# A change to a kernel

A Trainium2 kernel in Tile for eight cores. Each change is traced through the code before it is run; then its result is given, and at the end why.

## The inputs

From the reference program:

~~~python
D_MODEL = 2048
BATCH = 1
SEQ = 256
DEPTH = 1
GRID_W = 64
CTX_LEN = 256
N_MIXERS = 4
ALPHA = (2.0 * DEPTH) ** 0.25
BETA = (8.0 * DEPTH) ** -0.25
Q_BLOCK = 128
ROPE_THETA = 10000.0
LN_EPS = 1e-6
RMS_EPS = 1e-6
N_MOD = 6
HEAD_DIM = 128
GQA_HEADS = D_MODEL // HEAD_DIM
GQA_KV_HEADS = GQA_HEADS // 4
GQA_GROUP = GQA_HEADS // GQA_KV_HEADS
GQA_QKV = (GQA_HEADS + 2 * GQA_KV_HEADS) * HEAD_DIM
DIFF_HEADS = D_MODEL // (2 * HEAD_DIM)
POOL_WINDOWS = (2, 4, 8, 16)
POOL_GROUP = D_MODEL // len(POOL_WINDOWS)
N_GROUPS = 4
EXPERTS_PER_GROUP = 4
N_EXPERTS = N_GROUPS * EXPERTS_PER_GROUP
TOP_K = 2
EXPERT_FF = 3 * D_MODEL // 8
kernel_name = "hybrid_interleaved_diffusion_trunk"
_drawn_inputs = setup_float32
def setup_float32(seed: int = 0) -> dict:
    key = jax.random.key(0)
    ks = iter(jax.random.split(key, 32))
    d, L = D_MODEL, DEPTH
    nA, nB, nC, nD = _n_uses(0), _n_uses(1), _n_uses(2), _n_uses(3)
    def nrm(shape, std):
        return jax.random.normal(next(ks), shape, jnp.float32) * std
    return {
        'x': nrm((BATCH, SEQ, d), 1.0),
        'c': nrm((BATCH, d), 1.0),
        'ctx': nrm((BATCH, CTX_LEN, d), 1.0),
        'c_ctx': nrm((d,), 1.0),
        'mod_w': nrm((L, d, N_MOD * d), 0.5 * d ** -0.5),
        'mod_b': nrm((L, N_MOD * d), 0.02),
        'ln_g': 1.0 + nrm((L, 2, d), 0.05),
        'ln_b': nrm((L, 2, d), 0.02),
        'rt_grp_w': nrm((L, d, N_GROUPS), d ** -0.5),
        'rt_grp_b': nrm((L, N_GROUPS), 0.01),
        'rt_exp_w': nrm((L, d, N_EXPERTS), d ** -0.5),
        'rt_exp_b': nrm((L, N_EXPERTS), 0.01),
        'ex_w_gate': nrm((L, N_EXPERTS, d, EXPERT_FF), d ** -0.5),
        'ex_w_up': nrm((L, N_EXPERTS, d, EXPERT_FF), d ** -0.5),
        'ex_w_down': nrm((L, N_EXPERTS, EXPERT_FF, d), BETA * EXPERT_FF ** -0.5),
        'conv_in_w': nrm((nA, d, 3 * d), d ** -0.5),
        'conv_w': nrm((nA, 3, d), 3 ** -0.5),
        'conv_out_w': nrm((nA, d, d), BETA * d ** -0.5),
        'pool_w': nrm((nB, len(POOL_WINDOWS), POOL_GROUP, POOL_GROUP), BETA * POOL_GROUP ** -0.5),
        'pool_scale': 1.0 + nrm((nB, d), 0.1),
        'gqa_qkv_w': nrm((nC, d, GQA_QKV), d ** -0.5),
        'gqa_qk_norm': 1.0 + nrm((nC, 2, HEAD_DIM), 0.05),
        'gqa_out_w': nrm((nC, GQA_HEADS * HEAD_DIM, d), BETA * d ** -0.5),
        'diff_qkv_w': nrm((nD, d, 3 * d), d ** -0.5),
        'diff_lambda': nrm((nD, 4, HEAD_DIM), 0.1),
        'diff_subln': 1.0 + nrm((nD, 2 * HEAD_DIM), 0.05),
        'diff_out_w': nrm((nD, d, d), BETA * d ** -0.5),
    }
def setup_float32(seed=0):
    import zlib
    import numpy as np
    out = dict(_drawn_inputs(seed))
    spreads = {}
    factors = {'mod_b': 3.306, 'rt_grp_b': 64.0, 'rt_exp_b': 46.954}
    for name, (base, spread) in spreads.items():
        noise = np.random.default_rng([zlib.crc32(name.encode()), seed]).standard_normal(out[name].shape)
        drawn = base * np.exp(spread * noise) if base else spread * noise
        out[name] = __import__('jax').numpy.asarray(drawn.astype(out[name].dtype))
    for name, factor in factors.items():
        out[name] = (out[name] * factor).astype(out[name].dtype)
    return out
def setup_inputs():
    return {k: jnp.asarray(v).astype(jnp.bfloat16) for k, v in setup_float32(0).items()}
~~~

## The kernel

This version passes the check below. Parts that the changes do not touch are left out, as marked.

~~~python
from concourse import bass, mybir
ALPHA = 2.0 ** 0.25
EPS = 1e-6
ACT = mybir.ActivationFunctionType
ALU = mybir.AluOpType
AX = mybir.AxisListType
BF = mybir.dt.bfloat16
F32 = mybir.dt.float32
U32 = mybir.dt.uint32
CORES = ("core_a", "core_b", "hbm")
G = [list(range(8))]
KB = 1024
E = mybir.EngineType
ENG = (E.PE, E.DVE, E.Activation, E.Pool, E.SP)
def input_shard_spec():
    return {
        "c": (None, CORES),
        "mod_w": (None, CORES, None),
        "conv_w": (None, None, CORES),
        "conv_out_w": (None, CORES, None),
        "ex_w_gate": (None, CORES, None, None),
        "ex_w_up": (None, CORES, None, None),
        "ex_w_down": (None, CORES, None, None),
    }
def kernel(tc, ins, outs):
    nc = tc.nc
    out = outs[0]
    with (
        tc.sbuf_pool(name="big", bufs=1) as big,
        tc.sbuf_pool(name="sb", bufs=1) as sb,
        tc.psum_pool(name="ps", bufs=1) as psp,
        tc.manual_schedule(engines=set(ENG)),
    ):
        last = []
        def follow(d, before):
            tc.add_manual_dep(
                d.ins,
                before.ins.name,
                mybir.DependencyInfo(mybir.DependencyClass.Sync, mybir.DependencyReason.DATA),
                reason="pace",
            )
        def load(dst, src, after=()):
            n = dst.shape[1] // 2
            for h in (slice(0, n), slice(n, 2 * n)):
                d = nc.sync.dma_start(out=dst[:, h], in_=src[:, h])
                if len(last) >= 3:
                    follow(d, last[-3])
                for i in after:
                    follow(d, i)
                after = ()
                last.append(d)
        def at(name, shape, dt, kb):
            return big.tile(shape, dt, name=name, offset=int(kb * KB))
        allp_a = sb.tile([128, 8, 32], F32, name="allp_a")
        allp_b = sb.tile([128, 8, 32], F32, name="allp_b")
        allp_d = sb.tile([128, 8, 16], F32, name="allp_d")
        allp_c = sb.tile([128, 8, 16], F32, name="allp_c")
        recvb = sb.tile([128, 8, 16, 32], BF, name="recvb")
        h2a = sb.tile([128, 2, 2048], BF, name="h2a")
        comba = sb.tile([128, 2, 16], F32, name="comba")
        hgy = sb.tile([128, 8, 512], BF, name="hgy")
        send = sb.tile([128, 8, 16, 32], BF, name="send")
        x_sb = at("x_sb", [128, 2, 2048], BF, 0)
        m01 = [at(f"m01_{a}", [128, 4096], BF, 8 + 8 * a) for a in range(2)]
        win = [at(f"win{i}", [128, 16, 256], BF, 24 + 8 * i) for i in range(3)]
        wout = at("wout", [128, 2, 2048], BF, 136)
        rtg = at("rtg", [16, 128, 4], BF, 72)
        rte = at("rte", [16, 128, 16], BF, 73)
        gc = [at(f"gc{h}", [128, 256], F32, 80 + h) for h in range(2)]
        u = [at(f"u{h}", [128, 258], F32, 82 + 1.5 * h) for h in range(2)]
        y = at("y", [128, 2, 256], BF, 85)
        mrest = {i: at(f"m{i}", [128, 2, 2048], BF, kb) for i, kb in ((2, 144), (3, 152), (4, 72), (5, 80))}
        xT = at("xT", [128, 4096], BF, 48)
        hT = at("hT", [128, 4096], BF, 56)
        z1 = at("z1", [128, 16, 32], F32, 64)
        xn1 = at("xn1", [128, 16, 32], F32, 66)
        tmp1 = at("tmp1", [128, 16, 32], F32, 68)
        zz1 = at("zz1", [128, 16, 64], BF, 70)
        xTv = xT[:].rearrange("p (d t) -> p d t", d=16)
        hTv = hT[:].rearrange("p (d t) -> p d t", d=16)
        wg, wu, wd = {}, {}, {}
        for e, base in ((0, 88), (1, 0)):
            for f in range(3):
                wg[e, f] = at(f"wg{e}{f}", [128, 16, 256], BF, base + 16 * f)
                wu[e, f] = at(f"wu{e}{f}", [128, 16, 256], BF, base + 16 * f + 8)
            for q in range(4):
                wd[e, q] = at(f"wd{e}{q}", [128, 6, 512], BF, base + 48 + 6 * q)
        diag_g = at("diag_g", [128, 16, 128], BF, 72)
        Rr = at("Rr", [128, 2048], BF, 76)
        yg0 = at("yg0", [128, 2048], BF, 80)
        yg1 = [at(f"yg1_{i}", [128, 512], BF, 84 + i) for i in range(2)]
        acts = [at(f"act{f}", [128, 128], BF, 86 + 0.25 * f) for f in range(6)]
        rows1 = sb.tile([128, 128], BF, name="rows1")
        rows2 = sb.tile([128, 128], BF, name="rows2")
# ... lines 95 to 103 left out
        rtb = sb.tile([1, 20], BF, name="rtb")
# ... lines 105 to 109 left out
        pid_sp = nc.sync.partition_id()
        def load_win(i):
            load(
                win[i][:],
                ins["conv_in_w"][0, :, bass.ds(pid_sp * 256 + i * 2048, 256)].rearrange("(a p) f -> p a f", p=128),
            )
        def load_mod(i):
            load(mrest[i][:], ins["mod_w"][0, :, i * 2048 : (i + 1) * 2048].rearrange("(a p) f -> p a f", p=128))
        def load_g(e, f, after=()):
            load(wg[e, f][:], ins["ex_w_gate"][0, e, :, f * 256 : (f + 1) * 256].rearrange("(a p) f -> p a f", p=128), after)
        def load_u(e, f, after=()):
            load(wu[e, f][:], ins["ex_w_up"][0, e, :, f * 256 : (f + 1) * 256].rearrange("(a p) f -> p a f", p=128), after)
        def load_gu(e, f, after=()):
            load_g(e, f, after)
            load_u(e, f)
        def load_d(e, q):
            load(wd[e, q][:], ins["ex_w_down"][0, e, :, q * 512 : (q + 1) * 512].rearrange("(a p) f -> p a f", p=128))
        load_win(1)
# ... lines 128 to 132 left out
        ident = sb.tile([128, 128], BF, name="ident")
        upper = sb.tile([128, 128], BF, name="upper")
        ones = sb.tile([128, 128], BF, name="ones")
# ... lines 136 to 142 left out
        dmask = sb.tile([128, 32], F32, name="dmask")
        nc.vector.tensor_reduce(out=dmask[:], in_=ident[:].rearrange("p (q t) -> p t q", q=4), axis=AX.X, op=ALU.add)
        mean_w = sb.tile([128, 128], BF, name="mean_w")
        nc.vector.memset(mean_w[:], 1.0 / 2048)
        iota = sb.tile([128, 128], F32, name="iota")
        nc.gpsimd.iota(iota[:], pattern=[[1, 128]], base=0, channel_multiplier=0, allow_small_or_imprecise_dtypes=True)
        epst = sb.tile([128, 1], F32, name="epst")
        nc.gpsimd.memset(epst[:], EPS / ALPHA**2)
        junk = sb.tile([128, 4], F32, name="junk")
        pid_v = nc.vector.partition_id()
        pt = psp.tile([128, 128], BF, name="pt", tag="p0")
        nc.tensor.transpose(pt[:], rows1[:], ident[:])
        cols1 = sb.tile([128, 128], F32, name="cols1")
        nc.vector.tensor_copy(cols1[:], pt[:])
        s_act = sb.tile([128, 2], BF, name="s_act")
        nc.scalar.activation(s_act[:], cols1[:, 96:98], ACT.Silu)
        pt2 = psp.tile([128, 128], BF, name="pt2", tag="p1")
        nc.tensor.transpose(pt2[:], rows2[:], ident[:])
        cols2 = sb.tile([128, 128], F32, name="cols2")
# ... lines 162 to 167 left out
        ) as cc:
            sems = list(cc.sems)
            def gemv(ps, col, lhs):
                for a in range(2):
                    nc.tensor.matmul(ps[:, col : col + 1], lhsT=lhs(a), rhs=s_act[:, a : a + 1], start=(a == 0), stop=(a == 1))
            def scatter(src, dst, d0, d1):
                recv = sems.pop()
                inc = cc.remote_dma_broadcast_einops(
                    dst[:, :, d0:d1, :].rearrange("p r d t -> p r (d t)"),
                    src[:, :, d0:d1, :].rearrange("p r d t -> p r (d t)"),
                    remote_sem=recv,
                    rearrange="R p S f -> S p R f",
                )
                return recv, inc
            def send_mod(ps, n, name, allp):
                part = sb.tile([128, n], F32, name=f"part_{name}")
                nc.vector.tensor_copy(part[:], ps)
                recv = sems.pop()
                inc = cc.remote_dma_broadcast_einops(allp[:], part[:], remote_sem=recv, repeat="R p f -> S p R f")
                return recv, inc
            def recv_mod(h, n, name, bias, allp):
                res = sb.tile([128, n], F32, name=f"mod_{name}")
                cc.wait_inc(*h, acquire=[allp[:]])
                nc.vector.tensor_reduce(out=res[:], in_=allp[:].rearrange("p r f -> p f r"), axis=AX.X, op=ALU.add)
                nc.vector.tensor_tensor(out=res[:], in0=res[:], in1=bias, op=ALU.add)
                return res
            pm = psp.tile([128, 32], F32, name="pm", tag="p2")
# ... lines 195 to 197 left out
            rtw = sb.tile([128, 20, 16], BF, name="rtw")
            prt = psp.tile([128, 20, 16], BF, name="prt", tag="p6")
# ... lines 200 to 205 left out
            for k in range(8):
                px = psp.tile([128, 2, 256], BF, name=f"px{k}", tag=f"p{3 + k % 4}")
# ... lines 208 to 217 left out
            sc1 = sb.tile([128, 16], F32, name="sc1")
# ... lines 219 to 228 left out
            AB = xT[:, 0:1040].rearrange("p (d m) -> p d m", d=16)
# ... lines 230 to 232 left out
            for n, i in enumerate((1, 2, 0)):
                for h in range(2):
                    pc = psp.tile([128, 256], F32, name=f"pc{i}{h}", tag=f"p{2 * n + h}")
# ... lines 236 to 239 left out
                    if n == 1 and h == 0:
                        pm2 = psp.tile([128, 16], F32, name="pm2", tag="p7")
# ... lines 242 to 259 left out
            for k in range(8):
                po = psp.tile([128, 2, 256], F32, name=f"po{k}", tag=f"p{k % 7}")
# ... lines 262 to 269 left out
                for j in range(2):
# ... lines 271 to 273 left out
                    else:
                        nc.scalar.activation(dst[:, j], src[:, j], ACT.Copy, scale=m2[:, d : d + 1])
                    if k % 4 == 3 and j:
                        gate = ev
                if k == 3:
                    h_o = [scatter(send, recvb, 0, 8)]
                    pm34 = psp.tile([128, 32], F32, name="pm34", tag="p7")
                    for i in (3, 4):
                        for j in range(16):
                            gemv(pm34, (i - 3) * 16 + j, lambda a: mrest[i][:, a, j * 128 : (j + 1) * 128])
                    hb = send_mod(pm34[:], 32, "b", allp_b)
            h_o.append(scatter(send, recvb, 8, 16))
            load_u(0, 0, (gate,))
            load_gu(0, 1)
            load_mod(5)
            mod34 = recv_mod(hb, 32, "b", cols1[:, 48:80], allp_b)
            m3, m4 = mod34[:, 0:16], mod34[:, 16:32]
            A2 = sb.tile([128, 16], F32, name="A2")
            B2 = sb.tile([128, 16], F32, name="B2")
            nc.vector.scalar_tensor_tensor(out=A2[:], in0=m4, scalar=1.0, in1=g1, op0=ALU.add, op1=ALU.mult)
            nc.vector.scalar_tensor_tensor(out=B2[:], in0=m4, scalar=1.0, in1=b1, op0=ALU.add, op1=ALU.mult)
            nc.vector.tensor_tensor(out=B2[:], in0=B2[:], in1=m3, op=ALU.add)
            diag_a = xT[:, 2048:4096].rearrange("p (d m) -> p d m", d=16)
            R1 = hT[0:65, 2048:4096]
            nc.vector.tensor_copy(AB[:, :, 0], A2[:])
            nc.vector.tensor_copy(AB[:, :, 64], B2[:])
            for q in range(4):
                pR = psp.tile([65, 512], F32, name=f"pR{q}", tag=("p2", "p3", "p4", "p6")[q])
                for j in range(4):
                    nc.tensor.matmul(pR[:, j * 128 : (j + 1) * 128], lhsT=AB[:, 4 * q + j, :], rhs=ident[:], start=True, stop=True)
                if q % 2:
                    nc.vector.tensor_copy(R1[:, q * 512 : (q + 1) * 512], pR[:])
                else:
                    nc.scalar.copy(R1[:, q * 512 : (q + 1) * 512], pR[:])
            lgx = sb.tile([32, 16], F32, name="lgx")
            nc.gpsimd.memset(lgx[:], -3.0e38)
            for d in range(16):
                if d % 2:
                    nc.scalar.activation(diag_a[:, d, :], ident[:], ACT.Copy, scale=A2[:, d : d + 1])
                else:
                    nc.vector.tensor_scalar(diag_a[:, d, :], ident[:], A2[:, d : d + 1], None, ALU.mult)
            wAB = at("wAB", [128, 16, 41], F32, 66)
            ones_f = sb.tile([128, 32], F32, name="ones_f")
            nc.gpsimd.memset(ones_f[:], 1.0)
            nc.gpsimd.memset(wAB[:], 1.0 / 2048)
            rtwv = rtw[:].rearrange("p e d -> p d e")
            nc.gpsimd.tensor_tensor(out=wAB[:, :, 0:20], in0=rtwv, in1=A2[:].unsqueeze(2).broadcast_to([128, 16, 20]), op=ALU.mult)
            nc.gpsimd.tensor_tensor(out=wAB[:, :, 21:41], in0=rtwv, in1=B2[:].unsqueeze(2).broadcast_to([128, 16, 20]), op=ALU.mult)
            nc.scalar.activation(junk[:, 0:1], epst[:], ACT.Sqrt)
            def bc_t(v):
                return v.unsqueeze(2).broadcast_to([128, 16, 32])
            def bc_d(v):
                return v.unsqueeze(1).broadcast_to([128, 16, 32])
            pst = psp.tile([128, 64], F32, name="pst", tag="p1")
            pyt = [psp.tile([128, 256], F32, name=f"pyt{h}", tag=f"p{2 + h}") for h in range(2)]
            plg = psp.tile([32, 21], F32, name="plg", tag="p6")
            pz = [psp.tile([128, 256], F32, name=f"pz1{h}", tag=("p0", "p5")[h]) for h in range(2)]
            for h in range(2):
                sl = slice(8 * h, 8 * h + 8)
                cc.wait_inc(*h_o[h], acquire=[recvb[:, :, sl, :]])
                nc.tensor.matmul(pz[h][:], lhsT=ident[:], rhs=xo[:, sl, :].rearrange("p d t -> p (d t)"), start=True, stop=False)
                for r in range(8):
                    nc.tensor.matmul(
                        pz[h][:], lhsT=ident[:], rhs=recvb[:, r, sl, :].rearrange("p d t -> p (d t)"), start=False, stop=(r == 7)
                    )
                zv = pz[h][:].rearrange("p (d t) -> p d t", t=32)
                nc.scalar.copy(zz1[:, sl, 0:32], zv)
                nc.scalar.activation(zz1[:, sl, 32:64], zv, ACT.Square)
                nc.vector.tensor_copy(z1[:, sl, :], zv)
                if h == 0:
                    psa = psp.tile([32, 41], F32, name="psa", tag="p7")
                    for d in range(16):
                        nc.tensor.matmul(psa[:], lhsT=ones_f[:], rhs=wAB[:, d, :], start=(d == 0), stop=False, skip_group_check=True)
                    nc.tensor.matmul(
                        psa[:, 21:41], lhsT=ones[0:1, 0:32], rhs=rtb[:], start=False, stop=True, skip_group_check=True
                    )
                    sab = sb.tile([32, 41], F32, name="sab")
                    nc.vector.tensor_copy(sab[:], psa[:])
            for h in range(2):
                for d in range(8 * h, 8 * h + 8):
                    nc.tensor.matmul(pst[:], lhsT=mean_w[:], rhs=zz1[:, d, :], start=(d == 0), stop=(d == 15), skip_group_check=True)
                for d in range(8 * h, 8 * h + 8):
                    q, j = d // 4, d % 4
                    nc.tensor.matmul(
                        pyt[j // 2][32 * q : 32 * q + 32, (j % 2) * 128 : (j % 2 + 1) * 128], lhsT=zz1[:, d, 0:32], rhs=diag_a[:, d, :],
                        start=(j % 2 == 0), stop=False, tile_position=(0, 32 * q), skip_group_check=True,
                    )
            mu = sb.tile([128, 32], F32, name="mu")
            var = sb.tile([128, 32], F32, name="var")
            L1 = sb.tile([128, 32], BF, name="L1")
            rs1 = sb.tile([128, 1], F32, name="rs1")
            stdm = sb.tile([128, 32], F32, name="stdm")
# ... lines 366 to 368 left out
            nc.vector.tensor_scalar(var[:], var[:], 0.0, None, ALU.max)
            nc.scalar.activation(var[:], var[:], ACT.Sqrt, bias=epst[:])
            nc.vector.tensor_copy(L1[64:128, :], var[64:128, :])
            for h in range(2):
                for q in range(4):
                    nc.tensor.matmul(
                        pyt[h][32 * q : 32 * q + 32, :], lhsT=L1[0:65, :], rhs=R1[:, q * 512 + h * 256 : q * 512 + h * 256 + 256],
                        start=False, stop=True, tile_position=(0, 32 * q), skip_group_check=True,
                    )
            for d in range(16):
                nc.tensor.matmul(plg[:], lhsT=z1[:, d, :], rhs=wAB[:, d, 0:21], start=(d == 0), stop=(d == 15))
            nc.vector.tensor_tensor(out=stdm[:], in0=var[:], in1=dmask[:], op=ALU.mult)
            nc.vector.tensor_reduce(out=rs1[:], in_=stdm[:], axis=AX.X, op=ALU.add)
            nc.vector.reciprocal(rs1[:], rs1[:])
            h2t = hT[:, 0:512]
            nc.vector.tensor_scalar(h2t[:, 0:256], pyt[0][:], rs1[:], None, ALU.mult)
            nc.scalar.activation(h2t[:, 256:512], pyt[1][:], ACT.Copy, scale=rs1[:])
            nc.scalar.activation(junk[:, 1:2], epst[:], ACT.Silu)
            recv = sems.pop()
            inc = 0
            for q in range(4):
                for t in range(2):
                    inc += cc.remote_dma_broadcast_einops(
                        h2a[:, t, q * 512 : (q + 1) * 512], h2t[32 * q + 16 * t : 32 * q + 16 * t + 16, :], remote_sem=recv,
                        repeat="R p f -> S (R p) f",
                    )
            h_h2a = recv, inc
            pm5 = psp.tile([128, 16], F32, name="pm5", tag="p7")
            for j in range(16):
                gemv(pm5, j, lambda a: mrest[5][:, a, j * 128 : (j + 1) * 128])
            def warm(after, n):
                pw = psp.tile([128, 512], F32, name=f"pw_{after.ins.name}", tag="p7")
                for i in range(n):
                    mm = nc.tensor.matmul(pw[:], lhsT=ident[:], rhs=yg0[:, 0:512], start=True, stop=True)
                    if i == 0:
                        follow(mm, after)
            nc.gpsimd.memset(yg0[:], 0.0)
            pr = sb.tile([32, 20], F32, name="pr")
            nmu = sb.tile([32, 1], F32, name="nmu")
            nc.vector.scalar_tensor_tensor(out=nmu[:], in0=plg[:, 20:21], scalar=-1.0, in1=rs1[0:32, :], op0=ALU.mult, op1=ALU.mult)
            nc.vector.scalar_tensor_tensor(out=pr[:], in0=sab[:, 0:20], scalar=nmu[:], in1=sab[:, 21:41], op0=ALU.mult, op1=ALU.add)
            nc.vector.scalar_tensor_tensor(out=pr[:], in0=plg[:, 0:20], scalar=rs1[0:32, :], in1=pr[:], op0=ALU.mult, op1=ALU.add)
            nc.vector.tensor_copy(lgx[:, 0:4], pr[:, 0:4])
            mx = sb.tile([32, 8], F32, name="mx")
            ix = sb.tile([32, 8], U32, name="ix")
            ixf = sb.tile([32, 8], F32, name="ixf")
# ... lines 415 to 417 left out
            oh = sb.tile([32, 4], F32, name="oh")
            nc.vector.tensor_scalar(oh[:], iota[0:32, 0:4], ixf[:, 0:1], None, ALU.is_equal)
            nmx = sb.tile([32, 1], F32, name="nmx")
            nc.vector.tensor_scalar(nmx[:], mx[:, 0:1], -0.5, None, ALU.mult)
            th = sb.tile([32, 4], F32, name="th")
            nc.scalar.activation(th[:], lgx[:, 0:4], ACT.Tanh, bias=nmx[:], scale=0.5)
            lsel = sb.tile([32, 4, 4], F32, name="lsel")
# ... lines 425 to 428 left out
            mx2 = sb.tile([32, 8], F32, name="mx2")
            ix2 = sb.tile([32, 8], U32, name="ix2")
            ixf2 = sb.tile([32, 8], F32, name="ixf2")
            im = nc.vector.max(out=mx2[:], in_=lgx[:, 8:16])
            warm(im, 5)
            df = sb.tile([32, 1], F32, name="df")
            nc.vector.tensor_tensor(out=df[:], in0=mx2[:, 0:1], in1=mx2[:, 1:2], op=ALU.subtract)
            t2 = sb.tile([32, 1], F32, name="t2")
# ... lines 437 to 439 left out
            den = sb.tile([32, 4], F32, name="den")
            nc.vector.tensor_scalar(den[:], th[:], -1.0, 1.0, ALU.mult, ALU.add)
            nc.vector.reciprocal(den[:], den[:])
            pe = sb.tile([32, 4], F32, name="pe")
            nc.vector.scalar_tensor_tensor(out=pe[:], in0=th[:], scalar=1.0, in1=den[:], op0=ALU.add, op1=ALU.mult)
            pgs = sb.tile([32, 1], F32, name="pgs")
            nc.vector.tensor_reduce(out=pgs[:], in_=pe[:], axis=AX.X, op=ALU.add)
            nc.vector.reciprocal(pgs[:], pgs[:])
            w12 = sb.tile([32, 2], F32, name="w12")
# ... lines 449 to 451 left out
            wsel = sb.tile([32, 4], F32, name="wsel")
            wsel2 = sb.tile([32, 4], F32, name="wsel2")
# ... lines 454 to 456 left out
            comb = sb.tile([32, 4, 4], F32, name="comb")
            gate = nc.vector.tensor_tensor(
                out=comb[:], in0=oh[:].unsqueeze(2).broadcast_to([32, 4, 4]), in1=wsel[:].unsqueeze(1).broadcast_to([32, 4, 4]), op=ALU.mult
            )
            recv = sems.pop()
            inc = 0
            for t in range(2):
                inc += cc.remote_dma_broadcast_einops(
                    comba[:, t, :], comb[16 * t : 16 * t + 16].rearrange("p a b -> p (a b)"), remote_sem=recv, repeat="R p f -> S (R p) f"
                )
            hc = send_mod(pm5[:], 16, "c", allp_c)
            cc.wait_inc(*h_h2a, acquire=[h2a[:]])
            cc.wait_inc(recv, inc, acquire=[comba[:]])
            x2hi = sb.tile([128, 16, 32], BF, name="x2hi")
            x2lo = sb.tile([128, 16, 32], BF, name="x2lo")
            rsr = sb.tile([128, 32], F32, name="rsr")
            nc.vector.reciprocal(rsr[:], var[:])
            nc.vector.tensor_copy(mu[:], pst[:, 0:32])
            nc.gpsimd.tensor_tensor(out=xn1[:], in0=z1[:], in1=bc_d(mu[:]), op=ALU.subtract)
            nc.gpsimd.tensor_tensor(out=xn1[:], in0=xn1[:], in1=bc_d(rsr[:]), op=ALU.mult)
            nc.gpsimd.tensor_tensor(out=tmp1[:], in0=xn1[:], in1=bc_t(g1), op=ALU.mult)
            nc.gpsimd.tensor_tensor(out=tmp1[:], in0=tmp1[:], in1=bc_t(b1), op=ALU.add)
            nc.gpsimd.tensor_copy(x2hi[:], tmp1[:])
            nc.gpsimd.tensor_tensor(out=x2lo[:], in0=tmp1[:], in1=x2hi[:], op=ALU.subtract)
            load_gu(0, 2, (gate,))
            for q in range(4):
# ... lines 483 to 485 left out
            for q in range(4):
                load_d(1, q)
            nc.gpsimd.memset(Rr[:], 0.0)
            for d in range(16):
                nc.gpsimd.tensor_scalar(diag_g[:, d, :], ident[:], g2[:, d : d + 1], None, ALU.mult)
            cwt = sb.tile([128, 2, 2], F32, name="cwt")
            nc.vector.tensor_copy(cwt[:], comba[:, :, bass.ds(pid_v * 2, 2)])
            msk = sb.tile([128, 2, 2], BF, name="msk")
            nc.vector.tensor_scalar(msk[:], cwt[:], 0.0, None, ALU.is_gt)
            ppos = psp.tile([128, 2, 2], F32, name="ppos", tag="p5")
            nc.tensor.matmul(ppos[:, 0, :], lhsT=upper[:], rhs=msk[:, 0, :], start=True, stop=True)
            nc.tensor.matmul(ppos[:, 1, :], lhsT=ones[:], rhs=msk[:, 0, :], start=True, stop=False)
            nc.tensor.matmul(ppos[:, 1, :], lhsT=upper[:], rhs=msk[:, 1, :], start=False, stop=True)
            posm = sb.tile([128, 2, 2], F32, name="posm")
            nc.vector.tensor_scalar(posm[:], cwt[:], 0.0, -10000.0, ALU.is_gt, ALU.mult)
            nc.vector.scalar_tensor_tensor(out=posm[:], in0=posm[:], scalar=10000.0, in1=ppos[:], op0=ALU.add, op1=ALU.add)
            S = sb.tile([128, 2, 2, 128], BF, name="S")
            Sw = h2a[:, 1, 0:512].rearrange("p (t e c) -> p t e c", t=2, e=2)
            SwT = [sb.tile([128, 256], BF, name=f"SwT{e}") for e in range(2)]
            hg = hgy[:].rearrange("p r f -> p (r f)").rearrange("p (e d c) -> p e d c", e=2, d=16)
            def dispatch():
                for t in range(2):
                    for e in range(2):
                        nc.vector.tensor_scalar(S[:, t, e, :], iota[:], posm[:, t, e : e + 1], None, ALU.is_equal)
                for d2 in range(8):
                    pg = psp.tile([128, 2, 2, 128], F32, name=f"pgat{d2}", tag=f"p{d2 % 4}")
                    for j in range(2):
                        d = 2 * d2 + j
                        for t in range(2):
                            nc.tensor.matmul(
                                pg[:, j], lhsT=h2a[:, t, d * 128 : (d + 1) * 128], rhs=S[:, t], start=(t == 0), stop=(t == 1)
                            )
                    dst = hg[:, :, 2 * d2 : 2 * d2 + 2, :].rearrange("p e d c -> p d e c")
                    if d2 % 2:
                        nc.vector.tensor_copy(dst, pg[:])
                    else:
                        nc.scalar.copy(dst, pg[:])
            def weigh(transpose):
                for e in range(2):
                    if transpose:
                        ps = psp.tile([128, 256], BF, name=f"psw{e}", tag=f"p{e}")
                        for t in range(2):
                            nc.tensor.transpose(ps[:, t * 128 : (t + 1) * 128], Sw[:, t, e, :], ident[:])
                        nc.vector.tensor_copy(SwT[e][:], ps[:])
                    else:
                        for t in range(2):
                            nc.vector.tensor_scalar(
                                Sw[:, t, e, :], iota[:], posm[:, t, e : e + 1], cwt[:, t, e : e + 1], ALU.is_equal, ALU.mult
                            )
            def gate_up(e, middle=None):
                for f in range(6):
                    if middle and f in (1, 3):
                        middle(f == 3)
                    pgu = psp.tile([128, 2, 128], F32, name=f"pgu{e}{f}", tag=f"p{4 + f % 2}")
                    for i, w in enumerate((wg, wu)):
                        for k in range(16):
                            nc.tensor.matmul(
                                pgu[:, i, :], lhsT=w[e, f // 2][:, k, (f % 2) * 128 : (f % 2 + 1) * 128], rhs=hg[:, e, k, :],
                                start=(k == 0), stop=(k == 15),
                            )
                    sg = sb.tile([128, 128], F32, name="sg", tag="sg", bufs=2)
                    nc.scalar.activation(sg[:], pgu[:, 0, :], ACT.Silu)
                    nc.vector.tensor_tensor(out=acts[f][:], in0=sg[:], in1=pgu[:, 1, :], op=ALU.mult)
            def down(e, q, dst):
                for h in range(2):
                    pd = psp.tile([128, 256], F32, name=f"pd{e}{q}{h}", tag=f"p{6 + h}")
                    for f in range(6):
                        nc.tensor.matmul(
                            pd[:], lhsT=acts[f][:], rhs=wd[e, q][:, f, h * 256 : (h + 1) * 256], start=(f == 0), stop=(f == 5)
                        )
                    if h:
                        nc.scalar.copy(dst[:, 256:512], pd[:])
                    else:
                        nc.vector.tensor_copy(dst[:, 0:256], pd[:])
            dispatch()
            gate_up(0, weigh)
            for q in range(4):
                down(0, q, yg0[:, q * 512 : (q + 1) * 512])
            mod5 = recv_mod(hc, 16, "c", cols1[:, 80:96], allp_c)
            nc.vector.tensor_scalar(mod5[:], mod5[:], 1.0 / ALPHA, None, ALU.mult)
            nc.scalar.dma_start(out=Rr[0:1, :], in_=ins["ln_g"][0, 1:2, :])
            nc.scalar.dma_start(out=Rr[64:65, :], in_=ins["ln_b"][0, 1:2, :])
            gate_up(1)
            nc.scalar.activation(junk[:, 2:3], acts[5][:, 0:1], ACT.Sqrt, bias=epst[:], scale=0.0)
            zz = h2a[:, 0, 0:1024].rearrange("p (d f) -> p d f", d=16)
            st = psp.tile([128, 2, 32], F32, name="st", tag="p1")
            yps = [psp.tile([128, 256], F32, name=f"yps{h}", tag=f"p{4 * h}") for h in range(2)]
            def combine(q):
                for h in range(2):
                    pc = psp.tile([128, 2, 256], F32, name=f"pcm{q}{h}", tag=f"p{2 + h}")
                    for j in range(2):
                        jj = 2 * h + j
                        d = 4 * q + jj
                        nc.tensor.matmul(pc[:, j, :], lhsT=yg0[:, d * 128 : (d + 1) * 128], rhs=SwT[0][:], start=True, stop=False)
                        nc.tensor.matmul(
                            pc[:, j, :], lhsT=yg1[q % 2][:, jj * 128 : (jj + 1) * 128], rhs=SwT[1][:], start=False, stop=True
                        )
                    for j in range(2):
                        d = 4 * q + 2 * h + j
                        dst = send[:, :, d, :].rearrange("p r (t q) -> p t r q", t=2)
                        src = pc[:, j, :].rearrange("p (t r q) -> p t r q", t=2, q=16)
                        if h:
                            nc.vector.tensor_scalar(dst, src, mod5[:, d : d + 1], None, ALU.mult)
                        else:
                            nc.scalar.activation(dst, src, ACT.Copy, scale=mod5[:, d : d + 1])
                return scatter(send, recvb, 4 * q, 4 * q + 4)
            def reduce_piece(q):
                cc.wait_inc(*hq[q], acquire=[recvb[:, :, 4 * q : 4 * q + 4, :]])
                pzq = psp.tile([128, 128], F32, name=f"pz{q}", tag="p5")
                sl = slice(4 * q, 4 * q + 4)
                for n, part in enumerate((x2hi[:, sl, :], x2lo[:, sl, :])):
                    nc.tensor.matmul(pzq[:], lhsT=ident[:], rhs=part.rearrange("p d t -> p (d t)"), start=(n == 0), stop=False)
                for r in range(8):
                    nc.tensor.matmul(
                        pzq[:], lhsT=ident[:], rhs=recvb[:, r, sl, :].rearrange("p d t -> p (d t)"), start=False, stop=(r == 7)
                    )
                zv = pzq[:].rearrange("p (d t) -> p d t", t=32)
                nc.scalar.copy(zz[:, sl, 0:32], zv)
                nc.scalar.activation(zz[:, sl, 32:64], zv, ACT.Square)
            def stat_piece(q):
                for d in range(4 * q, 4 * q + 4):
                    first, lastd = d == 0, d == 15
                    nc.tensor.matmul(
                        st[:], lhsT=mean_w[:], rhs=zz[:, d, :].rearrange("p (a t) -> p a t", a=2), start=first, stop=lastd,
                        skip_group_check=True,
                    )
                for j in range(4):
                    nc.tensor.matmul(
                        yps[j // 2][32 * q : 32 * q + 32, (j % 2) * 128 : (j % 2 + 1) * 128], lhsT=zz[:, 4 * q + j, 0:32],
                        rhs=diag_g[:, 4 * q + j, :], start=(j % 2 == 0), stop=False, tile_position=(0, 32 * q), skip_group_check=True,
                    )
            hq = {}
            down(1, 0, yg1[0])
            for q in range(4):
                if q < 3:
                    down(1, q + 1, yg1[(q + 1) % 2])
                if q > 1:
                    stat_piece(q - 2)
                hq[q] = combine(q)
                if q:
                    reduce_piece(q - 1)
            stat_piece(2)
            reduce_piece(3)
            stat_piece(3)
            musq = sb.tile([128, 32], F32, name="musq")
            vr = sb.tile([128, 32], F32, name="vr")
            rstd = sb.tile([128, 1], F32, name="rstd")
            L = sb.tile([128, 32], BF, name="L")
            nc.scalar.activation(musq[:], st[:, 0, :], ACT.Square)
            nc.vector.tensor_tensor(out=vr[:], in0=st[:, 1, :], in1=musq[:], op=ALU.subtract)
            nc.vector.tensor_scalar(vr[:], vr[:], 0.0, None, ALU.max)
            nc.scalar.activation(vr[:], vr[:], ACT.Sqrt, bias=epst[:])
            nc.vector.tensor_scalar(L[0:64, :], st[0:64, 0, :], -1.0, None, ALU.mult)
            nc.vector.tensor_copy(L[64:128, :], vr[64:128, :])
# ... lines 640 to 642 left out
            for h in range(2):
                for q in range(4):
                    nc.tensor.matmul(
                        yps[h][32 * q : 32 * q + 32, :], lhsT=L[0:65, :], rhs=Rr[0:65, q * 512 + h * 256 : q * 512 + h * 256 + 256],
                        start=False, stop=True, tile_position=(0, 32 * q), skip_group_check=True,
                    )
            yo = h2a[:, 0, 1024:1536].rearrange("p (h f) -> p h f", h=2)
            ya = hgy[:].rearrange("p r f -> p (r f)").rearrange("p (h r f) -> p h r f", h=2, r=8)
            ov = out[0, :, :].rearrange("(r t) (q h f) -> h q t r f", t=32, q=4, h=2)
            nc.vector.tensor_scalar(yo[:, 0, :], yps[0][:], rstd[:], None, ALU.mult)
            nc.scalar.activation(yo[:, 1, :], yps[1][:], ACT.Copy, scale=rstd[:])
            ho = []
            for h in range(2):
                recv = sems.pop()
                inc = cc.remote_dma_broadcast_einops(ya[:, h], yo[:, h, :], remote_sem=recv, repeat="R p f -> S p R f")
                ho.append((recv, inc))
            for h in range(2):
                cc.wait_inc(*ho[h], acquire=[ya[:, h]])
                for q in range(4):
                    (nc.sync, nc.scalar)[q % 2].dma_start(out=ov[h, q], in_=ya[32 * q : 32 * q + 32, h])
~~~

## The check

Each version is built for the chip and then run in the instruction-level simulator with its race detector on. The run must end, and the outputs must be finite and agree with the reference within bounds. A version can fail by a data race, a semaphore race, a deadlock, NaN or inf, wrong values, a read of memory that it has not written, or a refusal by the build. The simulator fills memory that was never written with NaN and refuses most reads of bytes that still belong to an earlier tile. Tile gives a tile its slot at its first write; tiles of one tag take their slots in the order in which the code first writes them, while other ready work may be reordered; a deadlock over slots is found when the kernel is built.

## Change 1, to the kernel above

~~~diff
--- before.py
+++ after.py
@@ -286,6 +286,7 @@
             load_u(0, 0, (gate,))
             load_gu(0, 1)
             load_mod(5)
+            nc.scalar.activation(junk[:, 0:1], epst[:], ACT.Sqrt)
             mod34 = recv_mod(hb, 32, "b", cols1[:, 48:80], allp_b)
             m3, m4 = mod34[:, 0:16], mod34[:, 16:32]
             A2 = sb.tile([128, 16], F32, name="A2")
@@ -308,7 +309,7 @@
             lgx = sb.tile([32, 16], F32, name="lgx")
             nc.gpsimd.memset(lgx[:], -3.0e38)
             for d in range(16):
-                if d % 2:
+                if d % 3 == 2:
                     nc.scalar.activation(diag_a[:, d, :], ident[:], ACT.Copy, scale=A2[:, d : d + 1])
                 else:
                     nc.vector.tensor_scalar(diag_a[:, d, :], ident[:], A2[:, d : d + 1], None, ALU.mult)
@@ -319,7 +320,6 @@
             rtwv = rtw[:].rearrange("p e d -> p d e")
             nc.gpsimd.tensor_tensor(out=wAB[:, :, 0:20], in0=rtwv, in1=A2[:].unsqueeze(2).broadcast_to([128, 16, 20]), op=ALU.mult)
             nc.gpsimd.tensor_tensor(out=wAB[:, :, 21:41], in0=rtwv, in1=B2[:].unsqueeze(2).broadcast_to([128, 16, 20]), op=ALU.mult)
-            nc.scalar.activation(junk[:, 0:1], epst[:], ACT.Sqrt)
             def bc_t(v):
                 return v.unsqueeze(2).broadcast_to([128, 16, 32])
             def bc_d(v):
@@ -340,15 +340,6 @@
                 nc.scalar.copy(zz1[:, sl, 0:32], zv)
                 nc.scalar.activation(zz1[:, sl, 32:64], zv, ACT.Square)
                 nc.vector.tensor_copy(z1[:, sl, :], zv)
-                if h == 0:
-                    psa = psp.tile([32, 41], F32, name="psa", tag="p7")
-                    for d in range(16):
-                        nc.tensor.matmul(psa[:], lhsT=ones_f[:], rhs=wAB[:, d, :], start=(d == 0), stop=False, skip_group_check=True)
-                    nc.tensor.matmul(
-                        psa[:, 21:41], lhsT=ones[0:1, 0:32], rhs=rtb[:], start=False, stop=True, skip_group_check=True
-                    )
-                    sab = sb.tile([32, 41], F32, name="sab")
-                    nc.vector.tensor_copy(sab[:], psa[:])
             for h in range(2):
                 for d in range(8 * h, 8 * h + 8):
                     nc.tensor.matmul(pst[:], lhsT=mean_w[:], rhs=zz1[:, d, :], start=(d == 0), stop=(d == 15), skip_group_check=True)
@@ -377,6 +368,12 @@
                     )
             for d in range(16):
                 nc.tensor.matmul(plg[:], lhsT=z1[:, d, :], rhs=wAB[:, d, 0:21], start=(d == 0), stop=(d == 15))
+            psa = psp.tile([32, 41], F32, name="psa", tag="p7")
+            for d in range(16):
+                nc.tensor.matmul(psa[:], lhsT=ones_f[:], rhs=wAB[:, d, :], start=(d == 0), stop=False, skip_group_check=True)
+            nc.tensor.matmul(
+                psa[:, 21:41], lhsT=ones[0:1, 0:32], rhs=rtb[:], start=False, stop=True, skip_group_check=True
+            )
             nc.vector.tensor_tensor(out=stdm[:], in0=var[:], in1=dmask[:], op=ALU.mult)
             nc.vector.tensor_reduce(out=rs1[:], in_=stdm[:], axis=AX.X, op=ALU.add)
             nc.vector.reciprocal(rs1[:], rs1[:])
@@ -386,24 +383,21 @@
             nc.scalar.activation(junk[:, 1:2], epst[:], ACT.Silu)
             recv = sems.pop()
             inc = 0
-            for q in range(4):
-                for t in range(2):
-                    inc += cc.remote_dma_broadcast_einops(
-                        h2a[:, t, q * 512 : (q + 1) * 512], h2t[32 * q + 16 * t : 32 * q + 16 * t + 16, :], remote_sem=recv,
-                        repeat="R p f -> S (R p) f",
-                    )
+            h2q = h2t.rearrange("(q t l) f -> q t l f", q=4, t=2)
+            for t in range(2):
+                inc += cc.remote_dma_broadcast_einops(
+                    h2a[:, t, :].rearrange("p (q f) -> p q f", q=4), h2q[:, t], remote_sem=recv, repeat="R q l f -> S (R l) q f"
+                )
             h_h2a = recv, inc
-            pm5 = psp.tile([128, 16], F32, name="pm5", tag="p7")
-            for j in range(16):
-                gemv(pm5, j, lambda a: mrest[5][:, a, j * 128 : (j + 1) * 128])
             def warm(after, n):
-                pw = psp.tile([128, 512], F32, name=f"pw_{after.ins.name}", tag="p7")
+                pw = psp.tile([128, 512], F32, name=f"pw_{after.ins.name}", tag="p0")
                 for i in range(n):
-                    mm = nc.tensor.matmul(pw[:], lhsT=ident[:], rhs=yg0[:, 0:512], start=True, stop=True)
+                    mm = nc.tensor.matmul(pw[:], lhsT=ident[:], rhs=xT[:, 2048:2560], start=True, stop=True)
                     if i == 0:
                         follow(mm, after)
-            nc.gpsimd.memset(yg0[:], 0.0)
             pr = sb.tile([32, 20], F32, name="pr")
+            sab = sb.tile([32, 41], F32, name="sab")
+            nc.vector.tensor_copy(sab[:], psa[:])
             nmu = sb.tile([32, 1], F32, name="nmu")
             nc.vector.scalar_tensor_tensor(out=nmu[:], in0=plg[:, 20:21], scalar=-1.0, in1=rs1[0:32, :], op0=ALU.mult, op1=ALU.mult)
             nc.vector.scalar_tensor_tensor(out=pr[:], in0=sab[:, 0:20], scalar=nmu[:], in1=sab[:, 21:41], op0=ALU.mult, op1=ALU.add)
@@ -464,7 +458,6 @@
                 inc += cc.remote_dma_broadcast_einops(
                     comba[:, t, :], comb[16 * t : 16 * t + 16].rearrange("p a b -> p (a b)"), remote_sem=recv, repeat="R p f -> S (R p) f"
                 )
-            hc = send_mod(pm5[:], 16, "c", allp_c)
             cc.wait_inc(*h_h2a, acquire=[h2a[:]])
             cc.wait_inc(recv, inc, acquire=[comba[:]])
             x2hi = sb.tile([128, 16, 32], BF, name="x2hi")
@@ -532,10 +525,18 @@
                             nc.vector.tensor_scalar(
                                 Sw[:, t, e, :], iota[:], posm[:, t, e : e + 1], cwt[:, t, e : e + 1], ALU.is_equal, ALU.mult
                             )
+            def mod_c():
+                pm5 = psp.tile([128, 16], F32, name="pm5", tag="p2")
+                for j in range(16):
+                    gemv(pm5, j, lambda a: mrest[5][:, a, j * 128 : (j + 1) * 128])
+                hm["c"] = send_mod(pm5[:], 16, "c", allp_c)
+            hm = {}
             def gate_up(e, middle=None):
                 for f in range(6):
                     if middle and f in (1, 3):
                         middle(f == 3)
+                    if middle and f == 4:
+                        mod_c()
                     pgu = psp.tile([128, 2, 128], F32, name=f"pgu{e}{f}", tag=f"p{4 + f % 2}")
                     for i, w in enumerate((wg, wu)):
                         for k in range(16):
@@ -561,7 +562,7 @@
             gate_up(0, weigh)
             for q in range(4):
                 down(0, q, yg0[:, q * 512 : (q + 1) * 512])
-            mod5 = recv_mod(hc, 16, "c", cols1[:, 80:96], allp_c)
+            mod5 = recv_mod(hm["c"], 16, "c", cols1[:, 80:96], allp_c)
             nc.vector.tensor_scalar(mod5[:], mod5[:], 1.0 / ALPHA, None, ALU.mult)
             nc.scalar.dma_start(out=Rr[0:1, :], in_=ins["ln_g"][0, 1:2, :])
             nc.scalar.dma_start(out=Rr[64:65, :], in_=ins["ln_b"][0, 1:2, :])
@@ -616,14 +617,18 @@
                     )
             hq = {}
             down(1, 0, yg1[0])
-            for q in range(4):
-                if q < 3:
-                    down(1, q + 1, yg1[(q + 1) % 2])
-                if q > 1:
-                    stat_piece(q - 2)
-                hq[q] = combine(q)
-                if q:
-                    reduce_piece(q - 1)
+            down(1, 1, yg1[1])
+            hq[0] = combine(0)
+            down(1, 2, yg1[0])
+            hq[1] = combine(1)
+            reduce_piece(0)
+            down(1, 3, yg1[1])
+            stat_piece(0)
+            hq[2] = combine(2)
+            reduce_piece(1)
+            hq[3] = combine(3)
+            stat_piece(1)
+            reduce_piece(2)
             stat_piece(2)
             reduce_piece(3)
             stat_piece(3)
~~~

### Trace

1. Hunks in order.
   - The `junk[:, 0:1]` Sqrt moves ahead of `recv_mod(hb, ...)`.
   - The `diag_a` split between ScalarE and VectorE becomes `d % 3 == 2`.
   - The old Sqrt line goes.
   - The `psa` block (tag p7) leaves the `h == 0` branch and follows the `plg` matmuls. The `sab` copy moves to after `pr`.
   - The eight `h2a` broadcasts become two with four-dim views.
   - `pm5` and its gemv leave p7. `pw` moves from p7 to p0 and reads `xT[:, 2048:2560]`. The `yg0` memset goes.
   - `hc = send_mod(...)` goes. `mod_c` makes `pm5` in tag p2 at `f == 4` of `gate_up(0)` and fills `hm["c"]`, which `recv_mod` takes.
   - The tail loop is unrolled.

2. Sqrt and `diag_a`. `epst` is written by the early GpSimd memset, and the destination is a junk cell. With `d % 3 == 2`, d=2,5,8,11,14 go to ScalarE and the other 11 to VectorE, so d=0..15 are each written once. `A2` is written before both. Copy sits in every activation set by the Trainium skill's ScalarE page, so only timing changes. Closed.

3. `psa`. Tag p7 was last `pm34`, copied out by `send_mod(pm34[:], 32, "b", ...)`. The moved block starts at d=0, adds to d=15, and ends with `psa[:, 21:41]` from `rtb`. `wAB` occupies 66 to 68.5625 KiB (16·41·4 = 2624 bytes). Could something overwrite it before the later reads? `xn1` at 66 and `tmp1` at 68 are first written by GpSimd after `cc.wait_inc(*h_h2a...)`, later in code than the `psa` matmuls. `sab` is written before `pr` reads `sab[:, 0:20]`. Closed by that order.

4. `warm`. Tag p0 was last `pz[0]`, whose readers are the copies into `zz1` and `z1`; the next p0 tile after `pw` is `pgat0`. The operand `xT[:, 2048:2560]` is bytes 52 to 53 KiB, that is `diag_a[:, 0:4, :]`, all written in step 2's loop. The next owner is `wd[1, 0]` at 48 to 54 KiB, loaded by `load_d(1, q)`, later in code than the printed `warm(im, 5)`. With the filler no longer reading `yg0`, removing its memset leaves no unwritten read: `down(0, q, ...)` writes all four 512-column pieces before `combine`. Closed.

5. `h2a` broadcasts. Old: for each q,t, source rows 32q+16t to +15 go to partitions (R p), columns q·512 on. New: `h2q[:, t]` has element (q,l,f) at row 32q+16t+l; the target is partition (R l), column q·512+f. For q=3, t=1, l=15 the source row is 127, as before. The mapping agrees. The source has two dims stepping partitions, q by 32 and l by 1. The Trainium skill's DMA page warns that an SBUF-side pattern whose later dim steps partitions mis-addresses, since the DGE takes the partition from dim 0. Whether the collective helper splits the pattern by q before emitting is not printed. This stays open as a possible fault, not a certain one.

6. Semaphore for "c". `sems.pop()` now happens inside `mod_c`, after the pop for `comba`. Each pop still gives a distinct entry, and every core runs the same order. `mod_c` runs once, at f=4 of `gate_up(0, weigh)`; `gate_up(1)` has `middle=None`. `hm["c"]` exists before `recv_mod`. Closed.

7. Bank of `pm5`. p2 was last `pgat6` (d2=6, 6 % 4 = 2), copied out by `nc.scalar.copy`; the next p2 tile is `pcm00`. The `pgu` tiles use p4 and p5, `psw` p0 and p1. The bank is free, so the PSUM side closes.

8. SBUF operand of `pm5`. The gemv reads `mrest[5][:, a, j*128:...]`. `mrest` places index 5 at 80 KiB with shape [128, 2, 2048] in bf16: 2·2048·2 = 8192 bytes, so 80 to 88 KiB. Later tiles inside that range: `yg0` 80 to 84, `yg1` 84 to 86, and `acts[f]` at 86 + 0.25f KiB, 256 bytes each, so `acts[0]` to `acts[5]` fill 86 to 87.5 KiB. Before the change the last read of `mrest[5]` preceded the first write of each of these. Does it still?

9. Run `gate_up(0, weigh)`.
   - f=0: matmuls into `pgu00` (p4), Silu, then `nc.vector.tensor_tensor(out=acts[0][:], ...)`, the first write of `acts[0]`, bytes 86 to 86.25 KiB.
   - f=1, 2, 3: likewise `acts[1]`, `acts[2]`, `acts[3]`, up to 87 KiB.
   - f=4: only now `mod_c` issues the 32 matmuls reading `mrest[5]`. For a=1, j=8 the read starts at 80 KiB + 4096 + 2048 = 86 KiB, exactly the bytes of `acts[0]`.

   So `acts[0]` needs bytes that `mrest[5]` still holds until reads issued later.

10. What happens with that order. A tile's release depends on all its accessors, so `mrest[5]` is released only after the gemv at f=4. `acts[0]` takes its place at its first write, which must wait for that release. On TensorE, f=2 writes `pgu02` in p4, the one slot of that tag (`bufs=1`), which needs `pgu00` released; one reader of `pgu00` is the very `tensor_tensor` writing `acts[0]`, since `in1=pgu[:, 1, :]`. TensorE is in code order under `manual_schedule`, so the gemv stands behind f=2's matmuls. The chain closes: `acts[0]` write → gemv → f=2 matmuls → `pgu00` release → `acts[0]` write. Had the overlap not held the write back, the gemv would instead read activation bytes as weights.

11. Tail. The order is down1, combine0, down2, combine1, reduce0, down3, stat0, combine2, reduce1, combine3, stat1, reduce2. `yg1[0]` is rewritten by `down(1, 2)` after `combine(0)` read it, and `yg1[1]` by `down(1, 3)` after `combine(1)`. Only `stat_piece(1)` and `combine(3)` have swapped; `stat_piece(1)` reads `zz` filled by `reduce_piece(1)`, issued earlier. Closed.

12. Weighing. The cycle of steps 9 and 10 follows from printed offsets and holds on every schedule. It should be met while slots are assigned at build, ahead of any run. The partition pattern of step 5 is only possible. A read refusal at the overlapping bytes is the nearest alternative form. The forecast is a deadlock between `acts[0]` and the late gemv on `mrest[5]`.

Verdict before the run: it deadlocks (chance of passing: 4 in 100).

### Result

The version was refused by the build.

~~~text
AssertionError: an SBUF operand that walks partition rows in a dim other than its first is built with AP.rearrange_multi_partition, not passed as a plain AP: AP(tensor=Tile(name='hT_133', shape=VecI64([128, 4096]), dtype=dt.bfloat16, base_partition=0, manual_sbuf_range=None, manual_base_name=None, donated_from=None), offset=0, ap=[[131072, 4], [4096, 16], [1, 512]], const_val=None, runtime_checks=(), dep_tracking_offset=None)
~~~

## Trying a fix

Step 5 found it: the refused operand is `h2q[:, 0]` in `hT`, where 131072 is 32 rows of 4096 and [4096, 16] walks partitions again. Plain slices per q and t cure it. Steps 9 and 10 hold too, so `mod_c` must precede `acts[0]`.

~~~diff
--- before.py
+++ after.py
@@ -384,9 +384,10 @@
             recv = sems.pop()
             inc = 0
-            h2q = h2t.rearrange("(q t l) f -> q t l f", q=4, t=2)
-            for t in range(2):
-                inc += cc.remote_dma_broadcast_einops(
-                    h2a[:, t, :].rearrange("p (q f) -> p q f", q=4), h2q[:, t], remote_sem=recv, repeat="R q l f -> S (R l) q f"
-                )
+            for q in range(4):
+                for t in range(2):
+                    inc += cc.remote_dma_broadcast_einops(
+                        h2a[:, t, q * 512 : (q + 1) * 512], h2t[32 * q + 16 * t : 32 * q + 16 * t + 16, :], remote_sem=recv,
+                        repeat="R p f -> S (R p) f",
+                    )
             h_h2a = recv, inc
             def warm(after, n):
@@ -536,5 +537,5 @@
                     if middle and f in (1, 3):
                         middle(f == 3)
-                    if middle and f == 4:
+                    if middle and f == 0:
                         mod_c()
                     pgu = psp.tile([128, 2, 128], F32, name=f"pgu{e}{f}", tag=f"p{4 + f % 2}")
~~~

Each of the eight sends steps partitions in its first dim only, and their summed count stays in `h_h2a`. At f=0 the 32 gemv matmuls read `mrest[5]` before `acts[0]` is first written at 86 KiB, so the cycle is gone. `pm5` still falls between `pgat6` and `pcm00` in p2. The remaining risk is the moved `warm` operand and tag, whose other callers may lie in left-out lines. A pass is likely. Chance of passing: 85 in 100.

The patched version passed the check.

The run confirms that the operand refusal is gone and the two edits pass together; it tests neither alone, the build stop came before the predicted cycle could show, and the patched version was not run on a chip. The patch cures the fault for the check. It gives up the merging of eight sends into two and the place of `mod_c` at f=4. "`mod_c` must precede `acts[0]`" is too strong: placing `acts` outside 80 to 88 KiB would also remove that overlap.

## Why change 1 failed

The rule that decides comes from the message: an SBUF operand that walks partitions in a dim after its first must be built with `AP.rearrange_multi_partition`, not passed as a plain AP. The Trainium skill's DMA page gives the background: the partition is taken from dim 0 only. Before the change each call sliced one run of 16 rows, so every source had its partitions in dim 0.

On a chip. The build refuses this version, so no program exists and nothing reaches a chip.

The trace in hindsight. Step 5 reached the deciding fact, "two dims stepping partitions", then left it "open as a possible fault" because the helper's split was not printed. It asked how the data would land, not whether a plain AP of that form is accepted as an operand. The removed code answered for the safe form, with one run of 16 rows per call.

Steps 8 to 10 describe a real overlap, and the rule behind it holds: of overlapping placed tiles, each first write waits for the last use of the tiles written earlier on its bytes. The predicted cycle is likely, but no run showed it: the build stopped at the operand, and the patched version calls `mod_c()` at f=0, ahead of the first write of `acts[0]`. Step 12 ranked the cycle above the operand, though the refusal came first. Step 1 speaks of "four-dim views": `h2q` has four dims, but the source and the target passed to each send have three, as the message's list shows for the source.

To carry over. When a rearranged view is passed to a remote send as an SBUF operand, write out its [step, count] list: if any dim after the first walks partition rows, a plain AP is refused. Use the multi-partition form, or keep one send per run of rows.
